# A change to a kernel

A Trainium2 kernel in Tile. Each change is traced through the code before it is run; then its result is given, and at the end why.

## The inputs

From the reference program:

~~~python
D_MODEL = 2048
BATCH = 1
SEQ = 512
DEPTH = 2
N_MIXERS = 2
NORM_EPS = 1e-6
ATT_HEADS = 16
ATT_HEAD_DIM = 128
ATT_WIDTH = ATT_HEADS * ATT_HEAD_DIM
IDX_HEADS = 16
IDX_HEAD_DIM = 64
TOPK_MAX = 256
Q_BLOCK = 128
A_IN = 4 * ATT_WIDTH + IDX_HEADS * IDX_HEAD_DIM + IDX_HEAD_DIM + IDX_HEADS
REL_BUCKETS = 32
REL_MAX_DIST = 128
SSM_EXPAND = 2
SSM_INNER = SSM_EXPAND * D_MODEL
SSM_HEAD_DIM = 64
SSM_HEADS = SSM_INNER // SSM_HEAD_DIM
SSM_GROUPS = 8
SSM_STATE = 128
SSM_CONV = 4
SSM_CHUNK = 128
SSM_CONV_CH = SSM_INNER + 2 * SSM_GROUPS * SSM_STATE
B_IN = SSM_INNER + SSM_CONV_CH + SSM_HEADS
N_A_LAYERS = (DEPTH + N_MIXERS - 1) // N_MIXERS
N_B_LAYERS = DEPTH // N_MIXERS
kernel_name = "hybrid_dsa_ssd_interleaved"
_drawn_inputs = setup_inputs
def setup_inputs(seed: int = 0) -> dict:
    key = jax.random.key(seed)
    ks = jax.random.split(key, 16)
    f32 = jnp.float32
    x = jax.random.normal(ks[0], (BATCH, SEQ, D_MODEL), f32)
    norm_w = 1.0 + 0.02 * jax.random.normal(ks[1], (DEPTH, D_MODEL), f32)
    a_w_in = jax.random.normal(ks[2], (N_A_LAYERS, D_MODEL, A_IN), f32) * D_MODEL ** -0.5
    a_w_out = jax.random.normal(ks[3], (N_A_LAYERS, ATT_WIDTH, D_MODEL), f32) * ATT_WIDTH ** -0.5
    rel_bias = 0.5 * jax.random.normal(ks[4], (REL_BUCKETS, ATT_HEADS), f32)
    b_w_in = jax.random.normal(ks[5], (N_B_LAYERS, D_MODEL, B_IN), f32) * D_MODEL ** -0.5
    b_conv_w = jax.random.normal(ks[6], (N_B_LAYERS, SSM_CONV, SSM_CONV_CH), f32) * SSM_CONV ** -0.5
    b_conv_b = 0.01 * jax.random.normal(ks[7], (N_B_LAYERS, SSM_CONV_CH), f32)
    dt0 = jnp.exp(jax.random.uniform(ks[8], (N_B_LAYERS, SSM_HEADS), f32,
                                     math.log(1e-3), math.log(1e-1)))
    b_dt_bias = dt0 + jnp.log(-jnp.expm1(-dt0))
    b_a_log = jnp.log(jax.random.uniform(ks[9], (N_B_LAYERS, SSM_HEADS), f32, 1.0, 16.0))
    b_d = 1.0 + 0.1 * jax.random.normal(ks[10], (N_B_LAYERS, SSM_HEADS), f32)
    b_norm_w = 1.0 + 0.02 * jax.random.normal(ks[11], (N_B_LAYERS, SSM_INNER), f32)
    b_w_out = jax.random.normal(ks[12], (N_B_LAYERS, SSM_INNER, D_MODEL), f32) * SSM_INNER ** -0.5
    final_norm_w = 1.0 + 0.02 * jax.random.normal(ks[13], (D_MODEL,), f32)
    return {"x": x, "norm_w": norm_w, "a_w_in": a_w_in, "a_w_out": a_w_out, "rel_bias": rel_bias,
            "b_w_in": b_w_in, "b_conv_w": b_conv_w, "b_conv_b": b_conv_b, "b_dt_bias": b_dt_bias,
            "b_a_log": b_a_log, "b_d": b_d, "b_norm_w": b_norm_w, "b_w_out": b_w_out,
            "final_norm_w": final_norm_w}
def setup_inputs(seed=0):
    import zlib
    import numpy as np
    out = dict(_drawn_inputs(seed))
    spreads = {}
    factors = {'b_conv_b': 5.589, 'b_norm_w': 4.043, 'final_norm_w': 2.774}
    for name, (base, spread) in spreads.items():
        noise = np.random.default_rng([zlib.crc32(name.encode()), seed]).standard_normal(out[name].shape)
        drawn = base * np.exp(spread * noise) if base else spread * noise
        out[name] = __import__('jax').numpy.asarray(drawn.astype(out[name].dtype))
    for name, factor in factors.items():
        out[name] = (out[name] * factor).astype(out[name].dtype)
    return out
~~~

## The kernel

This version passes the check below.

~~~python
import math
from collections import deque
from contextlib import ExitStack
import numpy as np
import concourse.bass as bass
import concourse.tile as tile
from concourse import mybir
from concourse._compat import with_exitstack
F32 = mybir.dt.float32
F32R = mybir.dt.float32r
AF = mybir.ActivationFunctionType
ALU = mybir.AluOpType
AX = mybir.AxisListType.X
P = 128
S = 512
D = 2048
KD = D // P
NB = S // P
HA = 16
HI = 64
TOPK = 128
EPS = 1e-6
INNER = 4096
KI = INNER // P
HB = 64
G = 8
STATE = 128
LEAD = 3
HOP = 2
NEG = -1e30
FILL = -1e37
GONE = -3e38
C_NW0, C_NW1, C_FW, C_BNW, C_CW, C_CB, C_D = 0, 16, 32, 48, 80, 272, 320
NCOLS = 352
@with_exitstack
def kernel_body(
    ctx: ExitStack,
    tc: tile.TileContext,
    xT: bass.AP,
    wa: bass.AP,
    wav: bass.AP,
    wai: bass.AP,
    wao: bass.AP,
    wb: bass.AP,
    wbd: bass.AP,
    wbo: bass.AP,
    cols_in: bass.AP,
    heads_in: bass.AP,
    rel_in: bass.AP,
    onehot_in: bass.AP,
    outT: bass.AP,
):
    nc = tc.nc
    ve, sc, te, gp, sy = nc.vector, nc.scalar, nc.tensor, nc.gpsimd, nc.sync
    const = ctx.enter_context(tc.tile_pool(name="const", bufs=1))
    raw_pool = ctx.enter_context(tc.tile_pool(name="raw", bufs=2))
    slots = ctx.enter_context(tc.tile_pool(name="slots", bufs=90))
    small = ctx.enter_context(tc.tile_pool(name="small", bufs=24))
    banks = ctx.enter_context(tc.tile_pool(name="banks", bufs=8, space=bass.MemoryType.PSUM))
    dram = ctx.enter_context(tc.tile_pool(name="dram", bufs=1, space=bass.MemoryType.DRAM))
    ctx.enter_context(tc.manual_schedule())
    def T(name, dt=F32):
        return slots.tile([P, S], dt, tag="u", name=name)
    def SM(name, n=4):
        return small.tile([P, 4], F32, tag="sm", name=name)[:, :n]
    def PS(name):
        return banks.tile([P, S], F32, tag="s", name=name)
    def f(ap):
        return ap.bitcast(F32)
    def mul(out, a, b):
        ve.tensor_tensor(out=out, in0=a, in1=b, op=ALU.mult)
    def add(out, a, b):
        ve.tensor_tensor(out=out, in0=a, in1=b, op=ALU.add)
    def sub(out, a, b):
        ve.tensor_tensor(out=out, in0=a, in1=b, op=ALU.subtract)
    def split(hi, lo, src):
        sc.copy(out=hi, in_=src)
        yield HOP
        sub(lo, src, f(hi))
    def split_scaled(name, src, col):
        hi, lo = T(name + "h", F32R), T(name + "l", F32R)
        sc.activation(out=hi, in_=src, func=AF.Copy, scale=col)
        yield HOP
        ve.scalar_tensor_tensor(out=lo, in0=src, scalar=col, in1=f(hi), op0=ALU.mult, op1=ALU.subtract)
        return hi, lo
    cols = const.tile([P, NCOLS], F32, name="cols")
    heads = const.tile([HB, 2], F32, name="heads")
    sy.dma_start(out=cols, in_=cols_in)
    ve.tensor_scalar(out=cols[:, C_CW:C_D], in0=cols[:, C_CW:C_D], scalar1=0.5, scalar2=None, op0=ALU.mult)
    def col(base, k):
        return cols[:, base + k : base + k + 1]
    ones = const.tile([P, P], F32, name="ones")
    ident = const.tile([P, P], F32, name="ident")
    tri = const.tile([P, P], F32, name="tri")
    cmax = const.tile([P, P], F32, name="cmax")
    m0 = const.tile([P, P], F32, name="m0")
    ve.memset(ones, 1.0)
    ve.memset(cmax, 3e38)
    ve.memset(m0, 0.0)
    gp.affine_select(out=ident, in_=ones, pattern=[[1, P]], compare_op=ALU.is_equal, fill=0.0,
                     base=0, channel_multiplier=-1)
    gp.affine_select(out=tri, in_=ones, pattern=[[1, P]], compare_op=ALU.is_ge, fill=0.0,
                     base=0, channel_multiplier=-1)
    gp.affine_select(out=cmax, in_=cmax, pattern=[[-1, P]], compare_op=ALU.is_ge, fill=FILL,
                     base=0, channel_multiplier=1)
    gp.affine_select(out=m0, in_=m0, pattern=[[-1, P]], compare_op=ALU.is_ge, fill=NEG,
                     base=0, channel_multiplier=1)
    rbc = const.tile([P, S], F32, name="rbc")
    rcol = const.tile([P, 4], F32, name="rcol")
    qscale = const.tile([P, 4], F32, name="qscale")
    iwc = const.tile([P, NB, HA], F32, name="iwc")
    dt_tok = const.tile([P, NB, HB], F32, name="dt_tok")
    naloc = const.tile([P, NB, HB], F32, name="naloc")
    dtd = const.tile([P, 2, HB], F32, name="dtd")
    negA = const.tile([HB, 1], F32, name="negA")
    threads = []
    now = [0]
    def spawn(gen, delay=1):
        threads.append([now[0] + delay, gen])
    def run(gen):
        if gen is not None:
            spawn(gen, 0)
            step_threads()
    def step_threads():
        for th in list(threads):
            while th[0] <= now[0]:
                try:
                    th[0] = now[0] + max(next(th[1]) or 1, 1)
                except StopIteration:
                    threads.remove(th)
                    break
    class Dense:
        def __init__(self, src, ncol, nk, operand, evac, t0=0, t1=S, packed=False, early=None,
                     order=None, keep=(), given=None):
            self.order = list(order or range(nk // 4))
            self.keep, self.given = keep, given
            self.src, self.ncol, self.nk, self.operand, self.evac = src, ncol, nk, operand, evac
            self.t0, self.t1, self.packed, self.early = t0, t1, packed, early
            self.raw = {}
            self.w = {}
        def load(self, c, eng=sy):
            r = raw_pool.tile([P, 16 * P], F32, tag="raw", name="raw")
            src = self.src if self.nk == 16 else self.src[c]
            eng.dma_start(out=r[:, : 16 * self.ncol], in_=src.rearrange("p k j -> p (k j)"))
            n = 4 * self.ncol
            for u in range(4):
                self.raw[4 * c + u] = r[:, u * n : (u + 1) * n]
        def load_unit(self, u, eng):
            r = T("rawu")
            eng.dma_start(out=r, in_=self.src[:, 4 * u : 4 * u + 4].rearrange("p k j -> p (k j)"))
            self.raw[u] = r
        def split_hi(self, u):
            n = 4 * self.ncol
            if self.given and u in self.given.keep:
                return
            if self.packed:
                w = T("wp", F32R).rearrange("p (k j) -> p k j", k=4)
                self.w[u] = [w[:, :, : self.ncol], w[:, :, self.ncol : 2 * self.ncol], w[:, :, : 2 * self.ncol]]
            else:
                self.w[u] = [T(nm, F32R)[:, :n].rearrange("p (k j) -> p k j", k=4) for nm in ("wh", "wl")]
            sc.copy(out=self.w[u][0], in_=self.raw[u].rearrange("p (k j) -> p k j", k=4))
        def split_lo(self, u):
            if self.given and u in self.given.keep:
                return
            hi, lo = self.w[u][:2]
            sub(lo, self.raw.pop(u).rearrange("p (k j) -> p k j", k=4), f(hi))
        def mm(self, u, kk):
            first = u == self.order[0] and kk == 0
            if first:
                self.acc = PS("acc")
            ts, m = slice(self.t0, self.t1), self.ncol
            out = self.acc[:, : self.t1 - self.t0]
            held = self.given.w if self.given and u in self.given.keep else self.w
            w = [a[:, kk] for a in held[u]]
            k = 4 * u + kk
            xh, xl = self.operand(k)
            last = u == self.order[-1] and kk == 3
            if self.packed:
                te.matmul(out[: 2 * m], w[2], xh[:, ts], start=first, stop=last, skip_group_check=True)
                te.matmul(out[:m], w[0], xl[:, ts], start=False, stop=last, skip_group_check=True)
            else:
                te.matmul(out[:m], w[0], xh[:, ts], start=first, stop=False)
                te.matmul(out[:m], w[0], xl[:, ts], start=False, stop=False)
                te.matmul(out[:m], w[1], xh[:, ts], start=False, stop=last)
            if kk == 3 and u not in self.keep:
                del held[u]
            if last:
                run(self.evac(out if self.packed else out[:m]))
    class TokenMajor:
        given, early = None, None
        def __init__(self, src, operand, evac):
            self.src, self.operand, self.evac, self.nk = src, operand, evac, 64
            self.raw, self.w = {}, {}
        def load(self, c, eng=sy):
            r = raw_pool.tile([P, 16 * P], F32, tag="raw", name="raw")
            eng.dma_start(out=r, in_=self.src[c].rearrange("p k j -> p (k j)"))
            for u in range(4):
                self.raw[4 * c + u] = r[:, u * S : (u + 1) * S]
        def split_hi(self, u):
            self.w[u] = [T("wh", F32R), T("wl", F32R)]
            sc.copy(out=self.w[u][0], in_=self.raw[u])
        def split_lo(self, u):
            sub(self.w[u][1], self.raw.pop(u), f(self.w[u][0]))
        def mm(self, u, b):
            if u == 0 and b == 0:
                self.acc = [PS("acc") for _ in range(NB)]
            wh, wl = self.w[u]
            xh, xl = self.operand(u)
            bs, out = slice(b * P, (b + 1) * P), self.acc[b]
            te.matmul(out, xh[:, bs], wh, start=u == 0, stop=False)
            te.matmul(out, xh[:, bs], wl, start=False, stop=False)
            te.matmul(out, xl[:, bs], wh, start=False, stop=u == 15)
            if b == NB - 1:
                del self.w[u]
            if u == 15:
                run(self.evac(out, b))
    tiles = []
    units = []
    hooks = {}
    def dense(src, ncol, nk, operand, evac, **kw):
        d = Dense(src, ncol, nk, operand, evac, **kw)
        tiles.append(d)
        if d.early is None:
            for u in d.order:
                units.append((d, u))
        return d
    def at_unit(idx, fn):
        hooks.setdefault(idx, []).append(fn)
    def rms_chain(acc, count, want_cols, done):
        ss = PS("ss")
        for b in range(NB):
            te.matmul(ss[:, b : b + 1], acc[:, b * P : (b + 1) * P], ones[:, 0:1], start=True, stop=True)
        r = yield from rsqrt_cols(ss[:, :4], count)
        yield 1
        bc = PS("bc")
        for b in range(NB):
            te.matmul(bc[:, b * P : (b + 1) * P], r[:, b : b + 1].to_broadcast([P, P]), ident,
                      start=True, stop=True)
        ve.tensor_copy(out=rbc, in_=bc)
        if want_cols:
            ve.tensor_copy(out=rcol, in_=r)
        if done:
            done()
    def rsqrt_cols(ss, count):
        n = ss.shape[1]
        v, r, t = SM("v", n), SM("r", n), SM("t", n)
        ve.tensor_scalar(out=v, in0=ss, scalar1=1.0 / count, scalar2=EPS, op0=ALU.mult, op1=ALU.add)
        sc.activation(out=t, in_=v, func=AF.Sqrt)
        yield HOP
        ve.reciprocal(out=r, in_=t)
        mul(t, v, r)
        mul(t, t, r)
        ve.tensor_scalar(out=t, in0=t, scalar1=-0.5, scalar2=1.5, op0=ALU.mult, op1=ALU.add)
        mul(r, r, t)
        return r
    class SquareSum:
        def __init__(self):
            self.acc = None
        def push(self, x):
            q = T("sq")
            sc.activation(out=q, in_=x, func=AF.Square)
            yield HOP
            if self.acc is None:
                self.acc = q
            else:
                add(self.acc, self.acc, q)
    xf, xhl = {}, {}
    def load_x(k, eng):
        xf[k] = T("x")
        eng.dma_start(out=xf[k], in_=xT[k])
    def prep_x(k):
        xhl[k] = yield from split_scaled("x", xf[k], col(C_NW0, k))
    opA = lambda k: xhl[k]
    sum0 = SquareSum()
    def square_x():
        for k in range(KD):
            yield from sum0.push(xf.pop(k))
            yield 1
        yield from rms_chain(sum0.acc, D, True, after_rms0)
    def after_rms0():
        ve.tensor_scalar(out=qscale, in0=rcol, scalar1=P ** -0.5, scalar2=None, op0=ALU.mult)
    bias_scr = dram.tile([HA, P * 385], F32, name="bias_scr")
    def bias_setup():
        rel, oh = T("rel"), T("oh")
        sy.dma_start(out=rel[:32, :HA], in_=rel_in)
        sy.dma_start(out=oh[:32, :384], in_=onehot_in)
        yield 16
        r = PS("r")
        te.matmul(r[:HA, :384], rel[:32, :HA], oh[:32, :384], start=True, stop=True)
        rs, c0 = T("rs"), SM("c0", 1)
        ve.tensor_copy(out=c0[:HA], in_=r[:HA, 0:1])
        ve.tensor_scalar(out=rs[:HA, :384], in0=r[:HA, :384], scalar1=c0[:HA], scalar2=None, op0=ALU.subtract)
        dst = bias_scr.rearrange("h (p m) -> h p m", m=385)[:, :, 0:384]
        sy.dma_start(out=dst, in_=rs[:HA, None, :384].to_broadcast([HA, P, 384]))
    def bias_load(h):
        b = T("bias")
        src = bias_scr[h : h + 1, 127 : 127 + P * 384]
        src = src.rearrange("o (p m) -> (o p) m", m=384)[:, 0:256]
        sy.dma_start(out=b[:, :256], in_=src)
        return b[:, :256]
    iqhl = {}
    ikhl = []
    score = {}
    sel = {}
    def evac_iq(t):
        def go(ps):
            a, b = T("iqa", F32R), T("iqb", F32R)
            for q, h, l in ((a, slice(0, HI), slice(HI, P)), (b, slice(HI, P), slice(0, HI))):
                sc.copy(out=q[h, :384], in_=ps[h])
                yield HOP
                sub(q[l, :384], ps[h], f(q[h, :384]))
            iqhl[t] = (a, b)
        return go
    def evac_idx(ps):
        ik, iw = T("ik"), T("iw")
        mul(ik[:HI], ps[:HI], rbc[:HI])
        mul(iw[HI : HI + HA], ps[HI : HI + HA], rbc[HI : HI + HA])
        hi, lo = T("ikh", F32R), T("ikl", F32R)
        yield 1
        yield from split(hi[:HI], lo[:HI], ik[:HI])
        sy.dma_start(out=f(hi[HI:]), in_=f(hi[:HI]))
        sy.dma_start(out=f(lo[HI:]), in_=f(lo[:HI]))
        ikhl.extend([hi, lo])
        spawn(index_thread(iw), 14)
    def index_thread(iw):
        pt = PS("iwt")
        for b in range(NB):
            te.transpose(pt[:, b * HA : (b + 1) * HA], iw[HI : HI + HA, b * P : (b + 1) * P],
                         ident[HI : HI + HA, HI : HI + HA])
        ve.tensor_tensor(out=iwc, in0=pt[:, : NB * HA].rearrange("p (b h) -> p b h", h=HA),
                         in1=rcol[:, :, None].to_broadcast([P, NB, HA]), op=ALU.mult)
        ve.tensor_scalar(out=iwc, in0=iwc, scalar1=(HA * HI) ** -0.5, scalar2=None, op0=ALU.mult)
        yield 1
        hi, lo = ikhl
        pend = None
        for i in range(1, NB):
            w = (i + 1) * P
            s = T("score")
            score[i] = s
            for h in range(HA):
                q = iqhl[h // 2][h % 2]
                r = slice((h % 2) * HI, (h % 2 + 1) * HI)
                qs = slice((i - 1) * P, i * P)
                ps = PS("dots")
                te.matmul(ps[:, :w], q[:, qs], hi[:, :w], start=True, stop=False)
                te.matmul(ps[:, :w], q[r, qs], lo[r, :w], start=False, stop=True)
                rl = T("relu")
                yield 1
                sc.activation(out=rl[:, :w], in_=ps[:, :w], func=AF.Relu)
                yield HOP
                if h == 0:
                    ve.tensor_scalar(out=s[:, :w], in0=rl[:, :w], scalar1=iwc[:, i, h : h + 1], scalar2=None,
                                     op0=ALU.mult)
                else:
                    ve.scalar_tensor_tensor(out=s[:, :w], in0=rl[:, :w], scalar=iwc[:, i, h : h + 1],
                                            in1=s[:, :w], op0=ALU.mult, op1=ALU.add)
            dg = s[:, i * P : w]
            ve.tensor_tensor(out=dg, in0=dg, in1=cmax, op=ALU.min)
            spawn(topk_thread(i, w))
        iqhl.clear()
        ikhl.clear()
    def topk_thread(i, w):
        s = score.pop(i)
        for r in range(TOPK // 8):
            m8 = small.tile([P, 8], F32, tag="m8", name="m8")
            ve.max(out=m8, in_=s[:, :w])
            ve.match_replace(out=s[:, :w], in_to_replace=m8, in_values=s[:, :w], imm_value=GONE)
            yield i + 1
        ve.tensor_scalar(out=s[:, :w], in0=s[:, :w], scalar1=-2e38, scalar2=NEG, op0=ALU.is_gt, op1=ALU.mult)
        sel[i] = s
    silu_g, o_wait, og, oghl = {}, {}, {}, {}
    qhl, khl, vhl, bias_t = {}, {}, {}, {}
    def silu_from(ps, out):
        zr, t = T("zr"), T("th")
        ve.scalar_tensor_tensor(out=zr, in0=ps, scalar=0.5, in1=rbc, op0=ALU.mult, op1=ALU.mult)
        yield 1
        sc.activation(out=t, in_=zr, func=AF.Tanh)
        yield HOP
        ve.scalar_tensor_tensor(out=out, in0=t, scalar=1.0, in1=zr, op0=ALU.add, op1=ALU.mult)
    def evac_g(h):
        def go(ps):
            s = T("silug")
            yield from silu_from(ps, s)
            if h in o_wait:
                o = o_wait.pop(h)
                mul(o, o, s)
                og[h] = o
            else:
                silu_g[h] = s
        return go
    def evac_q(h):
        def go(ps):
            hi, lo = T("qh", F32R), T("ql", F32R)
            bias_t[h] = bias_load(h)
            yield from split(hi, lo, ps)
            qhl[h] = (hi, lo)
        return go
    def evac_k(h):
        def go(ps):
            kf, hi, lo = T("kf"), T("kh", F32R), T("kl", F32R)
            mul(kf, ps, rbc)
            yield 1
            yield from split(hi, lo, kf)
            khl[h] = (hi, lo)
            spawn(head_thread(h), 3)
        return go
    def evac_v(grp):
        def go(ps, b):
            hi, lo = T("vh", F32R), T("vl", F32R)
            vhl[grp, b] = (hi, lo)
            sc.activation(out=hi, in_=ps, func=AF.Copy, scale=rcol[:, b : b + 1])
            yield HOP
            ve.scalar_tensor_tensor(out=lo, in0=ps, scalar=rcol[:, b : b + 1], in1=f(hi), op0=ALU.mult,
                                    op1=ALU.subtract)
        return go
    def head_thread(h):
        qh, ql = qhl.pop(h)
        kh, kl = khl.pop(h)
        bias = bias_t.pop(h)
        la, lb, lc = T("la"), T("lb"), T("lc")
        prob = {3: la, 0: lb[:, :P], 2: lb[:, P:], 1: lc[:, : 2 * P]}
        pb = None
        for grp in ((3,), (2, 0), (1,)):
            ps = PS("sps")
            for i in grp:
                w = (i + 1) * P
                o = ps[:, P:] if i == 2 else ps[:, :w]
                qs = slice(i * P, w)
                te.matmul(o, qh[:, qs], kh[:, :w], start=True, stop=False)
                te.matmul(o, qh[:, qs], kl[:, :w], start=False, stop=False)
                te.matmul(o, ql[:, qs], kh[:, :w], start=False, stop=True)
            yield 2
            for i in grp:
                w = (i + 1) * P
                o = ps[:, P:] if i == 2 else ps[:, :w]
                l = prob[i]
                nm, sm = SM("nm", 1), SM("sm", 1)
                ve.scalar_tensor_tensor(out=l[:, :w], in0=o, scalar=qscale[:, i : i + 1],
                                        in1=(sel[i][:, :w] if i else m0), op0=ALU.mult, op1=ALU.add)
                if i:
                    add(l[:, w - 2 * P : w], l[:, w - 2 * P : w], bias)
                else:
                    add(l[:, :P], l[:, :P], bias[:, P:])
                yield 1
                ve.tensor_reduce(out=nm, in_=l[:, :w], op=ALU.max, axis=AX, negate=True)
                yield 1
                sc.activation(out=l[:, :w], in_=l[:, :w], func=AF.Exp, bias=nm, accum_out=sm)
                yield HOP
                ve.reciprocal(out=sm, in_=sm)
                ve.tensor_scalar(out=l[:, :w], in0=l[:, :w], scalar1=sm, scalar2=None, op0=ALU.mult)
            yield 1
        yield 2
        pt = {}
        for grp in ((0,), (1, 3), (2,)):
            ps = PS("ptp")
            n = 0
            hi, lo = T("pth", F32R), T("ptl", F32R)
            for j in grp:
                for i in range(j, NB):
                    te.transpose(ps[:, n + (i - j) * P : n + (i - j + 1) * P],
                                 prob[i][:, j * P : (j + 1) * P], ident)
                w = (NB - j) * P
                pt[j] = (hi[:, n : n + w], lo[:, n : n + w])
                n += w
            yield 2
            yield from split(hi[:, :n], lo[:, :n], ps[:, :n])
            yield 1
        yield 3
        o = PS("av")
        for j in range(NB):
            hs = slice((h % 4) * P, (h % 4 + 1) * P)
            vh, vl = vhl[h // 4, j]
            ph, pl = pt[j]
            te.matmul(o[:, j * P :], vh[:, hs], ph, start=j == 0, stop=False, skip_group_check=True)
            te.matmul(o[:, j * P :], vh[:, hs], pl, start=False, stop=False, skip_group_check=True)
            te.matmul(o[:, j * P :], vl[:, hs], ph, start=False, stop=j == NB - 1, skip_group_check=True)
            if h % 4 == 3:
                del vhl[h // 4, j]
        res = T("og")
        yield 2
        if h in silu_g:
            mul(res, o, silu_g.pop(h))
            og[h] = res
        else:
            sc.copy(out=res, in_=o)
            o_wait[h] = res
    def og_convert_thread():
        for h in range(HA):
            while h not in og:
                yield 1
            x = og.pop(h)
            hi, lo = T("ogh", F32R), T("ogl", F32R)
            yield from split(hi, lo, x)
            oghl[h] = (hi, lo)
        sel.clear()
    x1_scr = dram.tile([KD, P, S], F32, name="x1_scr")
    xres, x1hl = {}, {}
    sum1 = SquareSum()
    def res_load(src, j):
        xres[j] = T("xres")
        sy.dma_start(out=xres[j], in_=src[j])
    def evac_oa(j):
        def go(ps):
            x1 = xres.pop(j)
            add(x1, x1, ps)
            sy.dma_start(out=x1_scr[j], in_=x1)
            if j + 2 < KD:
                res_load(xT, j + 2)
            if j < KD - 1:
                yield 1
            x1hl[j] = yield from split_scaled("x1", x1, col(C_NW1, j))
            yield from sum1.push(x1)
            if j == KD - 1:
                oghl.clear()
                spawn(rms_chain(sum1.acc, D, False, None), 8)
        return go
    r_scr = dram.tile([HB, 768], F32, name="r_scr")
    dt_ready = [False]
    def evac_dt(ps):
        H = slice(0, HB)
        v, v2 = T("dtv")[H], T("dtl")[H]
        sc.copy(out=v2, in_=ps[HB:])
        yield HOP
        add(v, v2, ps[H])
        mul(v, v, rbc[H])
        yield 2
        ve.tensor_scalar(out=v, in0=v, scalar1=heads[:, 0:1], scalar2=None, op0=ALU.add)
        a, u, z, w, pz = T("a")[H], T("uu")[H], T("z")[H], T("w")[H], T("pz")[H]
        yield 1
        sc.activation(out=a, in_=v, func=AF.Abs)
        yield 1
        sc.activation(out=u, in_=a, func=AF.Exp, scale=-1.0)
        yield HOP
        ve.tensor_scalar(out=z, in0=u, scalar1=2.0, scalar2=None, op0=ALU.add)
        for c in range(2 * NB):
            yield 2
            ve.reciprocal(out=w[:, c * 64 : (c + 1) * 64], in_=z[:, c * 64 : (c + 1) * 64])
        yield 2
        mul(z, u, w)
        mul(w, z, z)
        yield 2
        ve.tensor_scalar(out=pz, in0=w, scalar1=1.0 / 15, scalar2=1.0 / 13, op0=ALU.mult, op1=ALU.add)
        for c in (11, 9, 7, 5, 3, 1):
            mul(pz, pz, w)
            ve.tensor_scalar(out=pz, in0=pz, scalar1=1.0 / c, scalar2=None, op0=ALU.add)
            yield 3
        mul(pz, pz, z)
        ve.tensor_scalar(out=v, in0=v, scalar1=0.0, scalar2=None, op0=ALU.max)
        yield 3
        dt = T("dt")[H]
        ve.scalar_tensor_tensor(out=dt, in0=pz, scalar=2.0, in1=v, op0=ALU.mult, op1=ALU.add)
        sc.activation(out=negA, in_=heads[:, 1:2], func=AF.Exp)
        yield HOP
        ve.tensor_scalar(out=negA, in0=negA, scalar1=-1.0, scalar2=None, op0=ALU.mult)
        ad, one = a, u
        ve.tensor_scalar(out=ad, in0=dt, scalar1=negA, scalar2=None, op0=ALU.mult)
        ve.memset(one, 1.0)
        yield 3
        scans = []
        for c in range(NB):
            t = T("scan")[H]
            n = S - c * P
            ve.tensor_tensor_scan(out=t[:, :n], data0=one[:, :n], data1=ad[:, c * P :], initial=0.0,
                                  op0=ALU.mult, op1=ALU.add)
            scans.append(t)
            yield 2
        r0, r1, r2, r3 = scans
        for o, src in ((0, r0[:, : 2 * P]), (256, r2[:, : 2 * P]), (512, r1[:, :P]), (640, r3[:, :P])):
            sy.dma_start(out=r_scr[:, o : o + src.shape[1]], in_=src)
        yield 8
        pt = PS("dtp")
        for c in range(NB):
            te.transpose(pt[:, c * HB : (c + 1) * HB], dt[:, c * P : (c + 1) * P], ident[H, H])
            te.transpose(pt[:, 256 + c * HB : 256 + (c + 1) * HB], scans[c][:, :P], ident[H, H])
        yield 2
        ve.tensor_copy(out=dt_tok, in_=pt[:, :256].rearrange("p (c h) -> p c h", h=HB))
        ve.tensor_scalar(out=naloc, in0=pt[:, 256:].rearrange("p (c h) -> p c h", h=HB), scalar1=-1.0, scalar2=None,
                         op0=ALU.mult)
        end = PS("end")
        for c, last in ((0, 2 * P - 1), (1, P - 1)):
            te.matmul(end[:, c * HB : (c + 1) * HB], scans[c][:, last : last + 1].to_broadcast([HB, P]), ident[H, H],
                      start=True, stop=True)
        yield 2
        ve.tensor_tensor(out=dtd, in0=end[:, : 2 * HB].rearrange("p (c h) -> p c h", h=HB), in1=naloc[:, :2], op=ALU.add)
        yield 1
        sc.activation(out=dtd, in_=dtd, func=AF.Exp)
        yield HOP
        ve.tensor_tensor(out=dtd, in0=dtd, in1=dt_tok[:, :2], op=ALU.mult)
        dt_ready[0] = True
    opB = lambda k: x1hl[k]
    bhl, chl, cbt, state_in, xs, xdt, yoff, decay, bcl = {}, {}, {}, {}, {}, {}, {}, {}, {}
    zs, yy, yg, yghl = {}, {}, {}, {}
    def conv_silu(ps, ct, out):
        rw, hh = T("rw"), T("hh")
        mul(rw, ps, rbc)
        yield 1
        sc.activation(out=hh, in_=rw, func=AF.Identity, scale=col(C_CW, 4 * ct + 3), bias=col(C_CB, ct))
        yield HOP
        for d in (1, 2, 3):
            ve.scalar_tensor_tensor(out=hh[:, d:], in0=rw[:, : S - d], scalar=col(C_CW, 4 * ct + 3 - d),
                                    in1=hh[:, d:], op0=ALU.mult, op1=ALU.add)
            yield 1
        t = rw
        sc.activation(out=t, in_=hh, func=AF.Tanh)
        yield HOP
        ve.scalar_tensor_tensor(out=out, in0=t, scalar=1.0, in1=hh, op0=ALU.add, op1=ALU.mult)
    def evac_bc(g, which):
        def go(ps):
            v = T("bcv")
            yield from conv_silu(ps, (KI if which is bhl else KI + G) + g, v)
            hi, lo = T("bch", F32R), T("bcl", F32R)
            yield 1
            yield from split(hi, lo, v)
            which[g] = (hi, lo, v)
            if which is chl:
                spawn(cb_thread(g), 8)
        return go
    def cb_thread(g):
        bh, bl, bv = bhl.pop(g)
        ch, cl, _ = chl.pop(g)
        cba, cbb = T("cba"), T("cbb")
        pa, pb = PS("cpa"), PS("cpb")
        for s, pp in ((0, pa[:, :256]), (2, pa[:, 256:]), (1, pb[:, :P]), (3, pb[:, P:256])):
            ss = slice(s * P, (s + 1) * P)
            ls = slice(s * P, (s // 2 + 1) * 256)
            te.matmul(pp, bh[:, ss], ch[:, ls], start=True, stop=False)
            te.matmul(pp, bh[:, ss], cl[:, ls], start=False, stop=False)
            te.matmul(pp, bl[:, ss], ch[:, ls], start=False, stop=True)
            if s == 2:
                yield 1
        for s in range(2):
            te.transpose(pb[:, 256 + s * P : 256 + (s + 1) * P], bv[:, s * P : (s + 1) * P], ident)
        yield 2
        cut = lambda a: a.rearrange("p (e l) -> p e l", l=P)
        tri2 = tri[:, None, :].to_broadcast([P, 2, P])
        ve.tensor_tensor(out=cut(cba)[:, 0:4:2], in0=cut(pa)[:, 0:4:2], in1=tri2, op=ALU.mult)
        sc.copy(out=cut(cba)[:, 1:4:2], in_=cut(pa)[:, 1:4:2])
        yield 1
        ve.tensor_tensor(out=cut(cbb)[:, :2], in0=cut(pb)[:, :2], in1=tri2, op=ALU.mult)
        bth, btl = T("bth", F32R)[:, :256], T("btl", F32R)[:, :256]
        yield from split(bth, btl, pb[:, 256:])
        cbt[g] = [cba[:, :256], cba[:, 256:], cbb[:, :256]]
        state_in[g] = (bth, btl, ch, cl)
    def evac_x(p):
        def go(ps):
            v = T("xs")
            yield from conv_silu(ps, p, v)
            xs[p] = v
        return go
    def evac_z(p):
        def go(ps):
            v = T("zs")
            yield from silu_from(ps, v)
            zs[p] = v
            yield from try_yg(p)
        return go
    yg_scr = dram.tile([KI, P, S], F32, name="yg_scr")
    sum2 = SquareSum()
    SPILL = 24
    def try_yg(p):
        if p in zs and p in yy:
            y = yy.pop(p)
            mul(y, y, zs.pop(p))
            if p < SPILL:
                sy.dma_start(out=yg_scr[p], in_=y)
                yg[p] = None
            else:
                yg[p] = y
            yield 1
            yield from sum2.push(y)
    def bc_load(p):
        ts = []
        for m in range(3):
            t = T("bc")
            src = r_scr[2 * p : 2 * p + 2, 256 * m : 256 * (m + 1)]
            sy.dma_start(out=t.rearrange("p (e l) -> p e l", e=2), in_=src[None].to_broadcast([P, 2, 256]))
            ts.append(t)
        bcl[p] = ts
    heads2 = lambda a: a.rearrange("p (c e d) -> p c e d", e=2, d=64)
    def xdt_make(p, d2):
        ps = PS("xst")
        for c in range(NB):
            te.transpose(ps[:, c * P : (c + 1) * P], xs[p][:, c * P : (c + 1) * P], ident)
        v, hi, lo = T("xdt"), T("xdh", F32R), T("xdl", F32R)
        hs = slice(2 * p, 2 * p + 2)
        yield 2
        ve.tensor_tensor(out=heads2(v), in0=heads2(ps), in1=dt_tok[:, :, hs, None].to_broadcast([P, NB, 2, 64]),
                         op=ALU.mult)
        ve.tensor_tensor(out=heads2(d2), in0=heads2(ps[:, :256]),
                         in1=dtd[:, :, hs, None].to_broadcast([P, 2, 2, 64]), op=ALU.mult)
        yield 1
        yield from split(hi, lo, v)
        xdt[p] = (hi, lo)
    def pairs_thread(p):
        bth, btl, ch, cl = state_in[p // 4]
        d2 = T("xd2")
        for e in range(2):
            yield from xdt_make(p + e, d2[:, 256 * e : 256 * e + 256])
        hi, lo = T("xd2h", F32R), T("xd2l", F32R)
        yield from split(hi, lo, d2)
        yield 8
        st = PS("st")[:, :256]
        blk = lambda a, s: a.rearrange("p (e c d) -> p c e d", e=2, c=2)[:, s]
        for s in range(2):
            ss = slice(s * P, (s + 1) * P)
            te.matmul(st, bth[:, ss], blk(hi, s), start=s == 0, stop=False)
            te.matmul(st, bth[:, ss], blk(lo, s), start=False, stop=False)
            te.matmul(st, btl[:, ss], blk(hi, s), start=False, stop=s == 1)
        sh, sl = T("sth", F32R)[:, :256], T("stl", F32R)[:, :256]
        yield 2
        yield from split(sh, sl, st)
        yield 5
        yo = PS("yo")
        for e in range(2):
            o, es = yo[:, 256 * e : 256 * e + 256], slice(e * P, (e + 1) * P)
            te.matmul(o, sh[:, es], ch[:, 256:], start=True, stop=False)
            te.matmul(o, sh[:, es], cl[:, 256:], start=False, stop=False)
            te.matmul(o, sl[:, es], ch[:, 256:], start=False, stop=True)
        t = T("yo")
        yield 2
        sc.copy(out=t, in_=yo)
        for e in range(2):
            yoff[p + e] = t[:, 256 * e : 256 * e + 256]
    BLOCK = (0, 2, None)
    def m_make(p, m):
        t = bcl[p][m]
        t3 = t.rearrange("p (e l) -> p e l", e=2)
        cb = cbt[p // 4][m]
        if m == 1:
            ex = T("ex")[:, :256]
            for e in range(2):
                r = slice(64 * e, 64 * e + 64)
                sc.activation(out=ex[r], in_=t3[r, e], func=AF.Exp)
            decay[p] = ex
            yield 1
        for e in range(2):
            parts = ((0, 256, BLOCK[m]),) if m < 2 else ((0, P, 1), (P, 256, 3))
            for a, b, s in parts:
                ve.tensor_scalar(out=t3[:, e, a:b], in0=t3[:, e, a:b], scalar1=naloc[:, s, 2 * p + e : 2 * p + e + 1],
                                 scalar2=0.0, op0=ALU.add, op1=ALU.min)
        yield 1
        sc.activation(out=t, in_=t, func=AF.Exp)
        yield HOP
        ve.tensor_tensor(out=t3, in0=t3, in1=cb[:, None, :].to_broadcast([P, 2, 256]), op=ALU.mult)
        hi, lo = T("mh", F32R), T("ml", F32R)
        yield 1
        yield from split(hi, lo, t)
        yield 8
        while m_next[0] != (p, m):
            yield 1
        yield from m_mul(p, m, hi, lo)
    yps = {}
    m_next = [(0, 0)]
    def m_mul(p, m, hi, lo):
        m_next[0] = (p, m + 1) if m < 2 else (p + 1, 0)
        if m == 0:
            yps[p] = (PS("yx"), PS("yl"))
        yx, yl = yps[p]
        xh, xl = xdt[p]
        two = lambda a: a.rearrange("p (e l) -> p e l", e=2)
        if m < 2:
            todo = [(BLOCK[m], yl if m else yx, hi, lo, True, False)]
        else:
            todo = [(1, two(yx)[:, :, P:], two(hi)[:, :, :P], two(lo)[:, :, :P], False, True),
                    (3, two(yl)[:, :, P:], two(hi)[:, :, P:], two(lo)[:, :, P:], False, True)]
        for s, out, mh, ml, first, last in todo:
            ss = slice(s * P, (s + 1) * P)
            te.matmul(out, xh[:, ss], mh, start=first, stop=False, skip_group_check=True)
            te.matmul(out, xh[:, ss], ml, start=False, stop=False, skip_group_check=True)
            te.matmul(out, xl[:, ss], mh, start=False, stop=last, skip_group_check=True)
        if m == 2:
            v = T("yy")
            while p not in yoff:
                yield 1
            yield 2
            x = xs.pop(p)
            del yps[p]
            late = slice(256, 512)
            mul(v[:, late], yoff.pop(p), decay.pop(p))
            ve.scalar_tensor_tensor(out=v[:, late], in0=x[:, late], scalar=col(C_D, p), in1=v[:, late],
                                    op0=ALU.mult, op1=ALU.add)
            yield 1
            for e in range(2):
                r, es = slice(64 * e, 64 * e + 64), slice(256 * e, 256 * e + 256)
                ve.scalar_tensor_tensor(out=v[r, :256], in0=x[r, :256], scalar=col(C_D, p)[r], in1=yx[r, es],
                                        op0=ALU.mult, op1=ALU.add)
                add(v[r, late], v[r, late], yl[r, es])
                yield 1
            yy[p] = v
            xdt.pop(p)
            bcl.pop(p)
            yield from try_yg(p)
    PACE = 11
    def ssd_thread():
        while not dt_ready[0]:
            yield 1
        bc_load(0)
        due = 0
        for p in range(KI):
            if p % 2 == 0 and p not in started:
                while p + 1 not in xs or p // 4 not in state_in:
                    yield 1
                started.add(p)
                spawn(pairs_thread(p), 0)
            if p + 1 < KI:
                bc_load(p + 1)
            while p not in xdt:
                yield 1
            for m in range(3):
                while now[0] < due:
                    yield 1
                due = now[0] + PACE
                spawn(m_make(p, m), 0)
                if p % 2 == 1 and m == 0 and p + 2 in xs and p + 1 < KI and (p + 1) // 4 in state_in:
                    started.add(p + 1)
                    spawn(pairs_thread(p + 1), 0)
            if p % 4 == 3 and p // 4 > 0:
                cbt.pop(p // 4 - 1)
                state_in.pop(p // 4 - 1)
    started = set()
    opO = lambda k: yghl[k]
    ygr = {}
    def yg_reload(p):
        if yg[p] is None:
            ygr[p] = T("ygr")
            sy.dma_start(out=ygr[p], in_=yg_scr[p])
        else:
            ygr[p] = yg[p]
    def yg_convert(p):
        yghl[p] = yield from split_scaled("yg", ygr.pop(p), col(C_BNW, p))
    x2 = {}
    sum3 = SquareSum()
    def residual_ob(t, ps, j, ts):
        mul(t, ps, rbc[:, ts])
        add(t, t, xres[j][:, ts])
    def evac_ob(j):
        def go(ps):
            t = PS("x2p") if j >= KD - 5 else T("x2")
            residual_ob(t, ps, j, slice(0, S))
            del xres[j]
            if j + 2 < KD:
                res_load(x1_scr, j + 2)
            yield 1
            yield from sum3.push(t)
            sc.activation(out=t, in_=t, func=AF.Copy, scale=col(C_FW, j))
            x2[j] = t
        return go
    def evac_last(half):
        def go(ps):
            j = KD - 1
            ts = slice(256 * half, 256 * half + 256)
            if half == 0:
                x2[j] = T("x2")
            t = x2[j][:, ts]
            residual_ob(t, ps, j, ts)
            q = T("sq")[:, :256]
            sc.activation(out=q, in_=t, func=AF.Square)
            sc.activation(out=t, in_=t, func=AF.Copy, scale=col(C_FW, j))
            yield HOP if half else 6
            ss = PS("ss")
            for b in range(2):
                c = slice(ts.start + b * P, ts.start + (b + 1) * P)
                te.matmul(ss[:, b : b + 1], sum3.acc[:, c], ones[:, 0:1], start=True, stop=False)
                te.matmul(ss[:, b : b + 1], q[:, b * P : (b + 1) * P], ones[:, 0:1], start=False, stop=True)
            r = yield from rsqrt_cols(ss[:, :2], D)
            yield 1 if half else 6
            bc = PS("bc")
            for b in range(2):
                te.matmul(bc[:, b * P : (b + 1) * P], r[:, b : b + 1].to_broadcast([P, P]), ident,
                          start=True, stop=True)
            rf = T("rf")[:, :256]
            sc.copy(out=rf, in_=bc[:, :256])
            yield 1
            for j in range(0, KD, 2):
                o = T("out")
                for e in range(2):
                    mul(o[:, 256 * e : 256 * e + 256], x2[j + e][:, ts], rf)
                sy.dma_start(out=outT[j : j + 2, :, ts].rearrange("j p l -> p j l"),
                             in_=o.rearrange("p (j l) -> p j l", j=2))
                yield 2
        return go
    U = []
    def mark():
        return len(units)
    EARLY_TILES = 4
    for t in range(8):
        dense(wa[t], P, 16, opA, evac_iq(t), t0=P, early=t if t < EARLY_TILES else None)
        if t == EARLY_TILES - 1:
            for u in range(4):
                for d in tiles:
                    units.append((d, u))
    dense(wai, 80, 16, opA, evac_idx)
    for h in range(12):
        dense(wa[8 + h], P, 16, opA, evac_g(h))
    for h in range(HA):
        if h % 4 == 0:
            d = TokenMajor(wav[h // 4], opA, evac_v(h // 4))
            tiles.append(d)
            for u in range(16):
                units.append((d, u))
        dense(wa[24 + 2 * h], P, 16, opA, evac_q(h))
        dense(wa[25 + 2 * h], P, 16, opA, evac_k(h))
    u_fill_a = mark()
    for h in range(12, HA):
        dense(wa[8 + h], P, 16, opA, evac_g(h))
    u_out_a = mark()
    for j in range(KD):
        dense(wao[j], P, 16, lambda k: oghl[k], evac_oa(j))
    u_b = mark()
    dense(wbd, HB, 16, opB, evac_dt, packed=True)
    zi = 0
    for g in range(G):
        dense(wb[KI + KI + g], P, 16, opB, evac_bc(g, bhl))
        dense(wb[KI + KI + G + g], P, 16, opB, evac_bc(g, chl))
        for q in range(4):
            dense(wb[KI + 4 * g + q], P, 16, opB, evac_x(4 * g + q))
        for _ in range(3):
            dense(wb[zi], P, 16, opB, evac_z(zi))
            zi += 1
    u_fill_b = mark()
    while zi < KI:
        dense(wb[zi], P, 16, opB, evac_z(zi))
        zi += 1
    u_out_b = mark()
    for j in range(KD - 1):
        dense(wbo[j], P, 32, opO, evac_ob(j))
    first_half = dense(wbo[KD - 1], P, 32, opO, evac_last(0), t1=256, keep=(4, 5, 6, 7))
    dense(wbo[KD - 1], P, 32, opO, evac_last(1), t0=256, order=range(7, -1, -1), given=first_half)
    u_end = mark()
    at_unit(1, lambda: spawn(bias_setup(), 0))
    at_unit(17, lambda: spawn(square_x(), 0))
    at_unit(u_fill_a, lambda: spawn(og_convert_thread(), 0))
    at_unit(u_out_a - 2, lambda: [res_load(xT, j) for j in range(2)])
    at_unit(u_b - 4, lambda: sy.dma_start(out=heads, in_=heads_in))
    at_unit(u_b, lambda: spawn(ssd_thread(), 1))
    EARLY = 18
    def convert_thread():
        for p in range(3):
            yg_reload(p)
        nxt = 3
        yield 1
        for p in range(KI):
            while p >= EARLY and now[0] < 4 * (u_out_b - 3):
                yield 1
            while p not in yg:
                yield 1
            while nxt < KI and nxt in yg and nxt <= p + 3:
                yg_reload(nxt)
                nxt += 1
            spawn(yg_convert(p), 0)
            if p < EARLY:
                yield 4
            else:
                yield 1
    at_unit(u_out_b - 24, lambda: spawn(convert_thread(), 0))
    at_unit(u_out_b + 5, lambda: spawn(rms_chain(sum2.acc, INNER, False, x1hl.clear), 0))
    at_unit(u_out_b + 1, lambda: [res_load(x1_scr, j) for j in range(2)])
    chunks = [(d, c) for d in tiles if d.early is None for c in range(1 if d.given else d.nk // 16)]
    nxt_chunk = [0]
    def load_next(eng=sy):
        if nxt_chunk[0] < len(chunks):
            d, c = chunks[nxt_chunk[0]]
            d.load(c, eng)
            nxt_chunk[0] += 1
    early = tiles[:EARLY_TILES]
    def load_early(u, eng):
        early[0].load_unit(u, eng)
        for k in range(4 * u, 4 * u + 4):
            load_x(k, eng)
            yield 1
        for d in early[1:]:
            d.load_unit(u, eng)
            yield 1
    def load_early_thread():
        for u in range(1, 4):
            yield from load_early(u, sc)
            yield 3
        load_next(sc)
        yield 8
        load_next(sc)
    for _ in load_early(0, sy):
        pass
    def prep_x_thread():
        for k in range(4, KD):
            spawn(prep_x(k), 0)
            yield 3
    def split_now(i):
        d, u = units[i]
        d.split_hi(u)
        d.split_lo(u)
    split_now(0)
    for k in range(4):
        for _ in prep_x(k):
            pass
    for i in range(1, LEAD):
        split_now(i)
    spawn(load_early_thread(), 0)
    spawn(prep_x_thread(), 3)
    for i in range(u_end):
        j = i + LEAD
        for kk in range(4):
            now[0] = 4 * i + kk
            if j < u_end and kk == 0:
                units[j][0].split_hi(units[j][1])
            if j < u_end and kk == 2:
                units[j][0].split_lo(units[j][1])
                if units[j][1] % 4 == 3 and units[j][0].early is None and not units[j][0].given:
                    load_next()
            if kk == 0:
                for fn in hooks.get(i, []):
                    fn()
            step_threads()
            units[i][0].mm(units[i][1], kk)
    now[0] += 1
    while threads:
        step_threads()
        now[0] += 1
def _rel_onehot():
    n = np.maximum(255 - np.arange(384), 0)
    nf = np.maximum(n, 1).astype(np.float32)
    large = 16 + (np.log(nf / np.float32(16)) / np.float32(math.log(8.0)) * np.float32(16)).astype(np.int32)
    bucket = np.where(n < 16, n, np.minimum(large, 31))
    return (bucket[None, :] == np.arange(32)[:, None]).astype(np.float32)
def _tiled(w):
    k, n = w.shape
    return np.ascontiguousarray(w.reshape(k // P, P, n // P, P).transpose(2, 1, 0, 3))
def _cols(v):
    return np.ascontiguousarray(v.reshape(-1, P).T)
def kernel(**inputs):
    import numpy as _np
    import concourse.bacc as _bacc
    import concourse.tile as _tile
    from concourse import mybir as _mybir
    from concourse.bass_utils import run_bass_kernel_spmd as _run
    v = {k: _np.asarray(a) for k, a in inputs.items()}
    a = v["a_w_in"][0]
    w = HA * P
    qk = _np.stack([a[:, i * w : (i + 1) * w].reshape(D, HA, P) for i in range(2)], axis=2)
    main = _np.concatenate([a[:, 4 * w : 4 * w + 1024], a[:, 3 * w : 4 * w], qk.reshape(D, 2 * w)], axis=1)
    wv = a[:, 2 * w : 3 * w].reshape(4, 4, P, 4, S)
    idx = a[:, 4 * w + 1024 :]
    b = v["b_w_in"][0]
    nb = INNER + INNER + 2 * G * STATE
    conv_w = v["b_conv_w"][0].reshape(4, 48, P).transpose(2, 1, 0).reshape(P, 192)
    dexp = _np.repeat(v["b_d"][0], 64)
    arrays = {
        "xT": _np.ascontiguousarray(v["x"][0].T).reshape(KD, P, S),
        "wa": _tiled(main),
        "wav": _np.ascontiguousarray(wv.transpose(3, 0, 2, 1, 4)),
        "wai": _np.ascontiguousarray(idx.reshape(KD, P, 80).transpose(1, 0, 2)),
        "wao": _tiled(v["a_w_out"][0]),
        "wb": _tiled(b[:, :nb]),
        "wbd": _np.ascontiguousarray(b[:, nb:].reshape(KD, P, HB).transpose(1, 0, 2)),
        "wbo": _np.ascontiguousarray(
            v["b_w_out"][0].reshape(2, KD, P, KD, P).transpose(3, 0, 2, 1, 4)),
        "cols": _np.ascontiguousarray(_np.concatenate(
            [_cols(v["norm_w"][0]), _cols(v["norm_w"][1]), _cols(v["final_norm_w"]), _cols(v["b_norm_w"][0]),
             conv_w, _cols(v["b_conv_b"][0]), _cols(dexp)], axis=1)),
        "heads": _np.ascontiguousarray(_np.stack([v["b_dt_bias"][0], v["b_a_log"][0]], axis=1)),
        "rel": _np.ascontiguousarray(v["rel_bias"]),
        "onehot": _rel_onehot(),
    }
    nc = _bacc.Bacc("TRN2", target_bir_lowering=False, num_devices=1)
    args = [nc.dram_tensor(n, x.shape, _mybir.dt.from_np(x.dtype), kind="ExternalInput").ap()
            for n, x in arrays.items()]
    args.append(nc.dram_tensor("out_0_dram", (KD, P, S), F32, kind="ExternalOutput").ap())
    with _tile.TileContext(nc) as tc:
        kernel_body(tc, *args)
    r = _run(nc, [arrays], core_ids=[0])
    out = r.results[0]["out_0_dram"].reshape(D, S)
    return _np.ascontiguousarray(out.T).reshape(1, S, D)
~~~

## The check

Each version is built for the chip and then run in the instruction-level simulator with its race detector on. The run must end, and the outputs must be finite and agree with the reference within bounds. A version can fail by a data race, a semaphore race, a deadlock, NaN or inf, wrong values, a read of memory that it has not written, or a refusal by the build. The simulator fills memory that was never written with NaN and refuses most reads of bytes that still belong to an earlier tile. Tile gives a tile its slot at its first write; tiles of one tag take their slots in the order in which the code first writes them, while other ready work may be reordered; a deadlock over slots is found when the kernel is built.

## Change 1, to the kernel above

~~~diff
--- before.py
+++ after.py
@@ -882,7 +882,7 @@
     U = []
     def mark():
         return len(units)
-    EARLY_TILES = 4
+    EARLY_TILES = 5
     for t in range(8):
         dense(wa[t], P, 16, opA, evac_iq(t), t0=P, early=t if t < EARLY_TILES else None)
         if t == EARLY_TILES - 1:
@@ -928,7 +928,7 @@
     dense(wbo[KD - 1], P, 32, opO, evac_last(1), t0=256, order=range(7, -1, -1), given=first_half)
     u_end = mark()
     at_unit(1, lambda: spawn(bias_setup(), 0))
-    at_unit(17, lambda: spawn(square_x(), 0))
+    at_unit(24, lambda: spawn(square_x(), 0))
     at_unit(u_fill_a, lambda: spawn(og_convert_thread(), 0))
     at_unit(u_out_a - 2, lambda: [res_load(xT, j) for j in range(2)])
     at_unit(u_b - 4, lambda: sy.dma_start(out=heads, in_=heads_in))
~~~

### Trace

1. Hunk 1 sets `EARLY_TILES` from 4 to 5. This touches the interleaving of `units`, the `rawu` loads (tag "u", 90 slots), the number of open `acc` banks (tag "s", 8 banks) and the list `chunks`. Hunk 2 moves the `square_x()` hook from unit 17 to unit 24. This touches the `xf` lifetimes, `sum0`, and when `rcol`, `qscale` and `rbc` are written.

2. Unit numbering. The early block is now 4 x 5 = 20 units, and tiles 5, 6, 7 take units 20-31. Formerly it was 16 units plus tiles 4-7 on units 16-31. Both give 32 units, so `dense(wai, 80, ...)` keeps units 32-35.

3. Are the `rawu` tiles loaded before their split? `load_early_thread` starts at tick 0. For u=1 it loads tile 0 and x4 at tick 0, x5-x7 at ticks 1-3, and tiles 1-4 at ticks 4-7. u=2 starts at tick 11 and u=3 at tick 22, with its last load at 29. Unit 5 (u=1, tile 0) splits at i=2, tick 8. Unit 10 splits at tick 28 and unit 15 at tick 48. Each load is written earlier in the code, so this closes.

4. Is each `xf[k]` there for `prep_x`? `prep_x_thread` spawns k=4 at tick 3 (it runs at 4), k=8 at 15, k=12 at 27 and k=15 at 36. The loads are at 0, 11, 22 and 25. The consumer `operand(12)` is first called at unit 15, tick 60. No gap there.

5. Do the raw chunks still line up? `load_next(sc)` at ticks 33 and 41 brings tiles 5 and 6. Unit 20 splits at i=17, tick 68. At j=23 the third call brings tile 7 into the slot that tile 5 gave up. The "raw" pool of 2 holds.

6. PSUM. Five `acc` banks are open from unit 4 to unit 15, plus `r` from `bias_setup`: six of eight. From unit 15 on, each tile that finishes is evacuated by `evac_iq` within a few ticks, and unit 20 opens only one more. Closed.

7. Slots of tag "u". Around tick 30: 16 x, under 30 `xhl`, about 10 `rawu`, about 8 weight tiles, and `rel`, `oh`, `rs`. Around unit 24: 16 x, 32 `xhl`, at most 12 iq tiles, about 8 weights, a few squares. Both stay well below 90.

8. Does the later `square_x` still finish before its results are read? The hook fires at i=24, kk=0, tick 96, and `step_threads()` runs it in that tick. Each k costs `yield HOP` (2) inside `push` plus `yield 1`: 3 ticks. The squares go out at 96 (k=0), 120 (k=8) and 141 (k=15). The last `add(self.acc, self.acc, q)` is at 143. After `yield 1`, at 144, `rms_chain` issues the `ss` matmuls, then `sc.activation(... AF.Sqrt)`. The next step is 146, and `yield 1` leads to 147, where `ve.tensor_copy(out=rbc, in_=bc)` is issued, then `rcol` and `after_rms0`.

9. The first reader of `rbc`. Unit 35 ends with i=35, kk=3, tick 143. There `mm` calls `run(self.evac(...))`, and `run` spawns with delay 0 and steps at once. `evac_idx` begins with `mul(ik[:HI], ps[:HI], rbc[:HI])` and the like for `iw`. That is tick 143, four ticks before the `tensor_copy` of tick 147.

10. Could another write cover `rbc`? It is a `const` tile with no memset, and the only writes are those in `rms_chain`. The call for `sum0` is the first of them. Could Tile put the copy ahead? Its dependencies follow the order in which the code issues the accesses, so a read traced first cannot depend on a later write; that write becomes a write after read. `manual_schedule` also keeps the written order.

11. The old hook for comparison: start at tick 68, k=15 at 113, `rbc` written at 119, ahead of 143. So the move of 28 ticks crosses the reader by four.

12. Other readers. `index_thread` is spawned at 146 with delay 14, tick 160, so `rcol` is ready. `evac_g(0)` ends at unit 39, tick 159, after 147. Only `evac_idx` is early.

13. Weighing: the early read of `rbc` is fixed by the Python tick order and occurs on every schedule. The bytes were never written, so the read itself is met first; NaN in `ik` and `iw` would follow from it. The forecast is a failure by a read of unwritten memory, reported either where the tile has no slot yet or in the simulator.

Verdict before the run: it reads memory that it has not written, or goes out of bounds (chance of passing: 3 in 100).

### Result

The version read memory that it had not written, or went out of bounds.

~~~text
RuntimeError: Attempt to read data for sbuf tensor rbc_94 (id: 13) accessed memory that's uninitialized
~~~

## Trying a fix

Steps 8 and 9 found this fault: `rbc_94` in the message is the `rbc` tile, read at tick 143 and written at 147. The setter is the hook at unit 24. A repair that moves only this hook has to start `square_x()` at unit 23 or sooner; unit 21 follows the longer early block.

~~~diff
--- before.py
+++ after.py
@@ -929,5 +929,5 @@
     u_end = mark()
     at_unit(1, lambda: spawn(bias_setup(), 0))
-    at_unit(24, lambda: spawn(square_x(), 0))
+    at_unit(21, lambda: spawn(square_x(), 0))
     at_unit(u_fill_a, lambda: spawn(og_convert_thread(), 0))
     at_unit(u_out_a - 2, lambda: [res_load(xT, j) for j in range(2)])
~~~

The hook at unit 21 starts at tick 84, so the copy into `rbc` is issued at tick 135, eight before `evac_idx` reads it, and `rcol` follows in that tick. `ss` and `bc` come after the five early banks are evacuated, and the `xf` tiles are released sooner than in the failing version. The remaining risk is a second fault behind the first, from five early tiles; bank and slot counts leave room, so a pass is likely. Chance of passing: 93 in 100.

The patched version passed the check.

The pass confirms that five early tiles hold with `square_x()` started at unit 21, and no second fault showed. The fault is cured: the write of `rbc` is now issued at tick 135, ahead of the reads at 143, so Tile makes those reads depend on it. The cost is three units of the hook's delay, seven kept to four. The run does not test units 22 and 23, and the patched version was not run on a chip.

## Why change 1 failed

Tile takes dependencies from the history of accesses to a tile, in the order in which the code issues them. A read issued before the tile's first write therefore gets no wait on that write.

Before the change, the hook at unit 17 alone put the write ahead of the read in the code's order. By the code a chip would be harmed (not run): leftover SBUF bytes would scale the index keys and weights, and so could spoil the top-k selection.

The trace in hindsight. The forecast was right, and by the real cause. Steps 8 and 9 decided it. Step 11 gives the protection in the earlier kernel, a write 24 ticks ahead of the reader.

The result settles step 13's doubt over where the report comes: the simulator made it, on a read of uninitialized memory. It also bears out step 10: nothing moved the copy ahead of the read. The patched version keeps `EARLY_TILES = 5` and passes, so the five early tiles of steps 2 to 7 were not the fault.

To carry over. When a hook that starts a generator chain is moved in a hand-scheduled kernel, add up the chain's yields to each write that a reader needs, and see that the code issues that write before the first read of it. Within one tick, the order of the calls decides.
